# A change to a kernel

A Trainium2 kernel in raw Bass. Each change is traced through the code before it is run; then its result is given, and at the end why.

## The inputs

From the reference program:

~~~python
D_MODEL = 1024
BATCH = 1
SEQ = 512
DEPTH = 1
N_BRANCH = 4
BRANCH_WIDTH = D_MODEL // 4
HEAD_DIM = 64
N_HEADS_SB = BRANCH_WIDTH // HEAD_DIM
N_HEADS_FOX = BRANCH_WIDTH // HEAD_DIM
D_CONV_A = BRANCH_WIDTH
D_SB = N_HEADS_SB * HEAD_DIM
D_FOX = N_HEADS_FOX * HEAD_DIM
D_CONF = BRANCH_WIDTH
CONV_A_WIDTH = 3
CONF_WIDTH = 31
Q_BLOCK = 128
D_IN_PROJ = 3 * D_CONV_A + 3 * D_SB + 3 * D_FOX + N_HEADS_FOX + 2 * D_CONF
N_GROUPS = 4
EXPERTS_PER_GROUP = 8
N_EXPERTS = N_GROUPS * EXPERTS_PER_GROUP
TOP_K_IN_GROUP = 2
D_EXPERT = D_MODEL // 4
EPS = 1e-6
kernel_name = "hybrid_gated_mixers_hmoe"
_drawn_inputs = setup_inputs
def setup_inputs(seed: int = 0) -> dict:
    key = jax.random.key(seed)
    ks = jax.random.split(key, 24)
    f32 = jnp.float32
    def nrm(k, shape, fan_in):
        return jax.random.normal(k, shape, f32) * (fan_in ** -0.5)
    def gain(k, shape):
        return 1.0 + 0.02 * jax.random.normal(k, shape, f32)
    def small(k, shape):
        return 0.02 * jax.random.normal(k, shape, f32)
    return {
        "x": jax.random.normal(ks[0], (BATCH, SEQ, D_MODEL), f32),
        "mix_norm_g": gain(ks[1], (DEPTH, D_MODEL)),
        "w_in": nrm(ks[2], (DEPTH, D_MODEL, D_IN_PROJ), D_MODEL),
        "b_forget": jax.random.uniform(ks[3], (DEPTH, N_HEADS_FOX), f32, 1.0, 5.0),
        "conv_a_w": nrm(ks[4], (DEPTH, CONV_A_WIDTH, D_CONV_A), CONV_A_WIDTH),
        "conf_dw_w": nrm(ks[5], (DEPTH, CONF_WIDTH, D_CONF), CONF_WIDTH),
        "conf_dw_b": small(ks[6], (DEPTH, D_CONF)),
        "conf_ln_g": gain(ks[7], (DEPTH, D_CONF)),
        "conf_ln_b": small(ks[8], (DEPTH, D_CONF)),
        "w_branch": nrm(ks[9], (DEPTH, N_BRANCH, BRANCH_WIDTH, D_MODEL), BRANCH_WIDTH),
        "w_gate": nrm(ks[10], (DEPTH, N_BRANCH, D_MODEL, D_MODEL), D_MODEL),
        "b_gate": small(ks[11], (DEPTH, N_BRANCH, D_MODEL)),
        "w_out": nrm(ks[12], (DEPTH, D_MODEL, D_MODEL), D_MODEL),
        "ffn_norm_g": gain(ks[13], (DEPTH, D_MODEL)),
        "w_router_group": nrm(ks[14], (DEPTH, D_MODEL, N_GROUPS), D_MODEL),
        "w_router_expert": nrm(ks[15], (DEPTH, D_MODEL, N_GROUPS, EXPERTS_PER_GROUP), D_MODEL),
        "w_expert_gate": nrm(ks[16], (DEPTH, N_EXPERTS, D_MODEL, D_EXPERT), D_MODEL),
        "w_expert_up": nrm(ks[17], (DEPTH, N_EXPERTS, D_MODEL, D_EXPERT), D_MODEL),
        "w_expert_down": nrm(ks[18], (DEPTH, N_EXPERTS, D_EXPERT, D_MODEL), D_EXPERT),
        "final_norm_g": gain(ks[19], (D_MODEL,)),
    }
def setup_inputs(seed=0):
    import zlib
    import numpy as np
    out = dict(_drawn_inputs(seed))
    spreads = {}
    factors = {'conf_dw_b': 2.875,
     'conf_ln_g': 4.015,
     'conf_ln_b': 11.432,
     'b_gate': 5.959,
     'final_norm_g': 7.978,
     'ffn_norm_g': 3.2}
    for name, (base, spread) in spreads.items():
        noise = np.random.default_rng([zlib.crc32(name.encode()), seed]).standard_normal(out[name].shape)
        drawn = base * np.exp(spread * noise) if base else spread * noise
        out[name] = __import__('jax').numpy.asarray(drawn.astype(out[name].dtype))
    for name, factor in factors.items():
        out[name] = (out[name] * factor).astype(out[name].dtype)
    return out
~~~

## The kernel

This version passes the check below. Parts that the changes do not touch are left out, as marked.

~~~python
from contextlib import ExitStack
import numpy as np
import concourse.bass as bass
from concourse import mybir
from concourse.alu_op_type import AluOpType as ALU
ACT = mybir.ActivationFunctionType
AX = mybir.AxisListType
F32 = mybir.dt.float32
F32R = mybir.dt.float32r
BF16 = mybir.dt.bfloat16
I32 = mybir.dt.int32
class Steps:
    def __init__(self, eng, sem):
        self.eng, self.sem, self.n = eng, sem, 0
    def mark(self, ins):
        ins.then_inc(self.sem, 1)
        self.n += 1
        return self.n
    def done(self, n=None):
        self.eng.wait_ge(self.sem, self.n if n is None else n)
    def link(self, ins):
        self.mark(ins)
        self.done()
def hybrid_trunk(nc, x, mix_norm_g, w_in, b_forget, conv_a_w, conf_dw_w, conf_dw_b, conf_ln_g,
                 conf_ln_b, w_branch, w_gate, b_gate, w_out, ffn_norm_g, w_router_group,
                 w_router_expert, w_expert_gate, w_expert_up, w_expert_down, final_norm_g, out):
    P = 128
    T, D = x.shape[1], x.shape[2]
    NT = T // P
    KC = D // P
    NB = w_branch.shape[1]
    BW = w_branch.shape[2]
    BJ = BW // P
    NH = b_forget.shape[1]
    HD = BW // NH
    NE = w_expert_gate.shape[1]
# ... lines 37 to 68 left out
    xn_dram = nc.dram_tensor("xn_dram", (T, D), F32, kind="Internal").ap()
    y_dram = nc.dram_tensor("y_dram", (2 * T, D), F32, kind="Internal").ap()
    main = ExitStack()
    with main:
        def region():
            return ExitStack()
        def sb(ctx, name, shape, dt=F32):
            return ctx.enter_context(nc.sbuf_tensor(name, [P] + list(shape), dt))
        def sem(name):
# ... lines 78 to 84 stand in the diff
        maskb = sb(main, "maskb", [P], BF16)
        strictb = sb(main, "strictb", [P], BF16)
        oneb = sb(main, "oneb", [P], BF16)
        eps = sb(main, "eps", [1])
        stat = sb(main, "stat", [3, NT])
        gmix = sb(main, "gmix", [KC])
        NROW = CA_W + CF_W + 3
        ch = sb(main, "ch", [BJ, NROW])
# ... lines 93 to 98 left out
        wr = sb(main, "wr", [KC, NG + NE])
        gffn_t = sb(main, "gffn_t", [KC])
        sq_part = sb(main, "sq_part", [NT, CG])
        cw = sb(main, "cw", [2, NT])
        SLOT = P // 2
        NPAIR = NE // 2
        slots = sb(main, "slots", [NPAIR + 1], I32)
        toks = sb(main, "toks", [NPAIR + 1], I32)
# ... lines 107 to 112 stand in the diff
        causal_r = sb(main, "causal_r", [T], F32R)
        dq = sb(main, "dq", [NT, NH])
        small = sb(main, "small", [2, 5])
        mix = region()
        yh = sb(mix, "yh", [NB, BJ, T], F32R)
        yl = sb(mix, "yl", [NB, BJ, T], F32R)
        first = region()
        junk = sb(first, "junk", [D])
# ... lines 121 to 132 left out
        dcum = sb(mix, "dcum", [NH, T])
# ... lines 134 to 157 left out
        moe = region()
        UNIT_E = KC * FE
        NU = 16
        ring_d = sb(moe, "ring_d", [4, UNIT_E])
        x2 = sb(moe, "x2", [NT, D])
        ring_a = sb(moe, "ring_a", [2, UNIT_E])
        xg = sb(moe, "xg", [2, D])
# ... lines 165 to 182 left out
        ro = sb(moe, "ro", [2, NT, NE])
        rv = sb(moe, "rv", [NT, 2, NE], F32R)
        rs = sb(moe, "rs", [14, NT])
        rc = sb(moe, "rc", [5, NE])
        rank = sb(moe, "rank", [NT, 2])
        rmask = sb(moe, "rmask", [NT, NE], BF16)
        gfin = sb(moe, "gfin", [D])
        hot = sb(moe, "hot", [NT, 2, P], F32R)
        xT = sb(moe, "xT", [KC, P])
        act_g = sb(moe, "act_g", [FE])
# ... lines 193 to 198 stand in the diff
        S = {name: sem(name) for name in (
            "pool_step act_step dve_step consts small_in tabs_ready x0 x1 x2s x3 sq_done root xn_ready "
            "xt_psum xt_hi xt_ready raw0 raw1 br0 br1 hi_ready split_ready unit_used "
            "tabs_psum free_p0 free_p1 "
            "ln_in ln_mean ln_cent ln_sq ln_var ln_root ln_norm ln_act y_ready ya ya_hi ya_split bf_in ff_abs ff_ln "
            "fbc_ready dc_psum dc_out dq_psum dq_out "
            "z_psum sp_min sp_ln sp_max sp_mask acc_done w_exp w_mask o_hi o_split wv_done "
# ... lines 206 to 220 stand in the diff
            n = UNIT_OF[name]
            eng.wait_ge(proj_free[n % 2], 2 * (n // 2 + 1))
        STEPS = NH * NT
# ... lines 224 to 238 left out
            return h // per, (h % per) * HD
        BR0 = 4
# ... lines 241 to 258 stand in the diff
            for t in range(NT):
                sp_e.dma_start(xt[:, t, :], x_v[t]).then_inc(x_in[t], 16)
# ... lines 261 to 268 left out
            sp_e.dma_start(bf[:, :], b_forget.to_broadcast([P, NH])).then_inc(S["bf_in"], 16)
# ... lines 270 to 284 left out
            def load_expert(w, kind, e, c=0):
                slot, n = ring_at(c, w)
                src = (eg_v, eu_v, ed_v)[kind]
# ... lines 288 to 302 stand in the diff
                    s = (GATE0 + cg) % 2
                    sp_e.wait_ge(S["split_ready"], g * CG + LOOP0 + cg - 1)
# ... lines 305 to 307 left out
                                   w_branch_v[g, :, :, cg * UC:(cg + 1) * UC]).then_inc(br_full[s], 16)
                    if (g > 1 or cg >= 2) and early < EARLY:
# ... lines 310 to 315 stand in the diff
            sp_e.wait_ge(S["split_ready"], OUT0 - 1)
            halves = (raw_full[s], br_full[s])
            for n in range(2):
                c = slice(n * KC // 2, (n + 1) * KC // 2)
                sp_e.dma_start(raw[:, s, n * KC // 2 * UC:(n + 1) * KC // 2 * UC].rearrange("p (c n) -> p c n", c=KC // 2),
                               w_out_v[:, c, 0:UC]).then_inc(halves[n], 16)
# ... lines 322 to 328 left out
            for t in range(NT):
                sp_e.wait_ge(S["xn2_scaled"], t + 1)
                sp_e.dma_start(xn_dram[t * P:(t + 1) * P, :], xn2[:, t, :]).then_inc(S["xn_out"], 16)
            for w in range(AFTER_GATES + 1, AFTER_OUT):
                load_unit_no(w)
            sp_e.dma_start(gfin[:, :], final_norm_g.rearrange("(o d) -> o d", o=1).to_broadcast([P, D])).then_inc(S["gfin_in"], 16)
            sp_e.wait_ge(S["lg_ps"], 1)
            load_unit_no(AFTER_OUT)
# ... lines 337 to 372 stand in the diff
        def _(pool):
            st = Steps(pool, S["pool_step"])
            def select(t, cols, op, fill_v, base, step, mult, view=None):
                ap = t[:, 0:cols] if view is None else view
                return pool.affine_select(out=ap, in_=ap, compare_op=op, fill=fill_v, base=base,
                                          pattern=[[step, cols]], channel_multiplier=mult)
            for t, v in ((ident, 0.0), (causal, 1.0), (neg_tri, -1.0), (neg_one, -1.0), (avg, 1.0 / BW),
                         (maskb, 0.0), (strictb, 1.0), (oneb, 1.0), (eps, EPS)):
# ... lines 381 to 385 left out
            st.mark(pool.iota(row_no[:, :, :], pattern=[[2 * P, NT], [1, 2]], base=-UNUSED, channel_multiplier=2,
                              allow_small_or_imprecise_dtypes=True))
# ... lines 388 to 395 left out
            pool.sem_inc(S["consts"], 1)
# ... lines 397 to 399 left out
            for j in range(BJ):
                st.link(pool.tensor_scalar(axb[:, j, :], ca[:, j, 0:T], ch[:, j, 0:1], None, ALU.mult))
                for i in range(1, CA_W):
                    st.link(pool.tensor_scalar(gs[:, i % 2, :], ca[:, j, i:i + T], ch[:, j, i:i + 1], None, ALU.mult))
                    st.link(pool.tensor_tensor(axb[:, j, :], axb[:, j, :], gs[:, i % 2, :], ALU.add))
                pool.tensor_tensor(axb[:, j, :], axb[:, j, :], ab[:, j, :], ALU.mult).then_inc(S["ya"], 1)
            for j in range(BJ):
                pool.wait_ge(S["ya_hi"], j + 1)
                pool.tensor_tensor(yl[:, 0, j, :], axb[:, j, :], yh[:, 0, j, :].bitcast(F32), ALU.subtract).then_inc(S["ya_split"], 1)
            for n in range(STEPS):
                h, kt, q0 = stick_step(n)
                pool.wait_ge(S["sp_max"], n + 1)
# ... lines 412 to 417 stand in the diff
            last_token = pool.to_reg(T - 1)
# ... lines 419 to 467 stand in the diff
            def split_hi(u, n):
                s = u % 2
# ... lines 470 to 474 left out
                act.activation(wh[:, s, 0:n], raw[:, s, 0:n], ACT.Copy).then_inc(S["hi_ready"], 1)
            act.preload_act_table(ACT.Sqrt)
            for t in range(NT):
                act.wait_ge(x_in[t], 16)
                act.activation(junk[:, :], xt[:, t, :], ACT.Square, accum_out=stat[:, 0, t:t + 1]).then_inc(S["sq_done"], 1)
                act.wait_ge(S["sq_done"], t + 1)
                if t == 0:
                    act.wait_ge(S["consts"], 1)
                act.activation(stat[:, 1, t:t + 1], stat[:, 0, t:t + 1], ACT.Sqrt, bias=eps[:, 0:1], scale=1.0 / D).then_inc(S["root"], 1)
            act.wait_ge(S["g_in"], 32)
            for c in range(KC):
                act.wait_ge(S["xt_psum"], c + 1)
                act.activation(xh[:, c, :], bank[(c + 4) % 8][:, :], ACT.Copy, scale=gmix[:, c:c + 1]).then_inc(S["xt_hi"], 1)
# ... lines 488 to 490 left out
            def x_hi_part(k, part):
# ... lines 492 to 500 left out
                act.activation(wh[:, s, part_of], raw[:, s, part_of], ACT.Copy).then_inc(S["hi_ready" if part else "hi_part"], 1)
            split_hi(1, KC * PROJ[1][2])
            for u, (name, _, cols) in enumerate(PROJ):
# ... lines 504 to 506 left out
                if name in ("u", "ax", "ab", "sk", "fk"):
                    dst = {"u": cu[:, :, CF_W - 1:], "ax": axb, "ab": ab, "sk": k_s, "fk": k_f}[name]
                    for j in range(BJ):
                        act.activation(dst[:, j, :], pair[j][:, :], ACT.Copy).then_inc(free, 1)
# ... lines 511 to 513 left out
                elif name in ("sq", "fq"):
                    for j in range(BJ):
                        act.activation({"sq": q_s, "fq": q_f}[name][:, j, :], pair[j][:, :], ACT.Copy, scale=SCALE).then_inc(free, 1)
                elif name == "sv":
                    for j in range(2):
                        act.activation(sv[:, 2 * j:2 * j + 2, :], pair[j][:, :].rearrange("p (t n) -> p t n", t=2), ACT.Copy).then_inc(free, 1)
                elif name == "fv":
                    for t in range(NT):
                        ins = act.activation(fv[:, t, :], bank[4 + t][:, 0:BW], ACT.Copy)
# ... lines 523 to 557 left out
            for n in range(STEPS + 1):
                if n < STEPS:
# ... lines 560 to 565 left out
                    act.activation(gs[:, n % 2, :], bank[6 + n % 2][:, :], ACT.Identity, scale=-1.0,
                                   bias=bg_neg[:, g * KC + d:g * KC + d + 1]).then_inc(S["xg_neg"], 1)
# ... lines 568 to 572 left out
                    act.activation(lg[:, 0:m], lg[:, 0:m], ACT.Exp, bias=small[:, n % 2, 2:3],
                                   accum_out=small[:, n % 2, 3:4]).then_inc(S["l_exp"], 1)
# ... lines 575 to 578 left out
                    k, part = (n + 3) // 2, (n + 1) % 2
# ... lines 580 to 602 left out
            def gate_sigmoid(g, cg):
                for m in range(2):
# ... lines 605 to 607 left out
                    act.activation(gs[:, m, :], bank[m][:, :], ACT.Sigmoid,
                                   bias=bg[:, bass.ds(d, 1)]).then_inc(S["gate_mul"], 1)
            def gate_hi(g, cg):
# ... lines 611 to 614 left out
                act.activation(wh[:, s, :], raw[:, s, :], ACT.Copy).then_inc(S["hi_ready"], 1)
            act.wait_ge(S["xb_ps"], STEPS)
            act.wait_ge(S["xg_free"], STEPS)
# ... lines 618 to 622 left out
            for c in range(KC):
                act.wait_ge(S["h_add"], 2 * KC - (KC - 1 - c))
                act.activation(xh[:, c, :], hsum[:, c, :], ACT.Copy).then_inc(S["h_hi"], 1)
            def squares(cg):
                act.wait_ge(S["x2_ready"], 2 * (cg + 1))
                for t in range(NT):
                    if NT * cg + t >= 2:
                        act.wait_ge(S["sq2"], NT * cg + t - 1)
                    act.activation(bank[7][:, t % 2 * UC:(t % 2 + 1) * UC], x2[:, t, cg * UC:(cg + 1) * UC], ACT.Square,
                                   accum_out=sq_part[:, t, cg:cg + 1]).then_inc(S["sq2"], 1)
            def router_input(cg):
                c = 2 * cg
                act.wait_ge(S["xt2_ps"], c + 1)
                act.activation(xt2[:, c % 4, :], bank[4][:, :], ACT.Copy).then_inc(S["xt2_a"], 1)
# ... lines 637 to 645 left out
            act.activation(stat[:, 1, :], stat[:, 0, :], ACT.Sqrt, bias=eps[:, 0:1], scale=1.0 / D).then_inc(S["root2"], 1)
            router_input(CG - 1)
            act.wait_ge(S["recip2"], 1)
            for t in range(NT):
                act.activation(xn2[:, t, :], x2[:, t, :], ACT.Copy, scale=stat[:, 2, t:t + 1]).then_inc(S["xn2_scaled"], 1)
            act.wait_ge(S["lg_d"], 1)
            act.activation(rg[:, 3, :, :], rg[:, 2, :, :], ACT.Exp).then_inc(S["lg_act"], 1)
            act.wait_ge(S["lg_e"], 1)
# ... lines 654 to 670 stand in the diff
            with act.If(most > SLOT):
# ... lines 672 to 686 stand in the diff
            def stt(out_, a, s, b, o0, o1):
                return dve.scalar_tensor_tensor(out=out_, in0=a, scalar=s, in1=b, op0=o0, op1=o1)
            def lo(dst, src, hi):
                return dve.tensor_tensor(dst, src, hi.bitcast(F32), ALU.subtract)
# ... lines 691 to 694 left out
            def residual(cg):
                if cg == 0:
                    dve.wait_ge(S["x2_in"], 16 * NT)
                for b in range(2):
                    dve.wait_ge(S["out_ps"], 2 * cg + b + 1)
                    cols = slice(cg * UC, (cg + 1) * UC)
                    dve.tensor_tensor(x2[:, 2 * b:2 * b + 2, cols], x2[:, 2 * b:2 * b + 2, cols],
                                      bank[2 * (cg % 2) + b][:, :].rearrange("p (t n) -> p t n", t=2), ALU.add).then_inc(S["x2_ready"], 1)
# ... lines 703 to 706 left out
            for t in range(NT):
                dve.wait_ge(S["root"], t + 1)
                st.link(dve.reciprocal(stat[:, 2, t:t + 1], stat[:, 1, t:t + 1]))
                dve.tensor_scalar(xt[:, t, :], xt[:, t, :], stat[:, 2, t:t + 1], None, ALU.mult).then_inc(S["xn_ready"], 1)
            for c in range(KC):
                dve.wait_ge(S["xt_hi"], c + 1)
                stt(xl[:, c, :], bank[(c + 4) % 8][:, :], gmix[:, c:c + 1], xh[:, c, :].bitcast(F32), ALU.mult, ALU.subtract).then_inc(S["xt_ready"], 1)
# ... lines 714 to 716 left out
            def x_lo_part(k, part):
                s = (GATE0 + k) % 2
                dve.wait_ge(S["hi_ready" if part else "hi_part"], (GATE0 if part else 0) + k + 1)
                part_of = slice(part * HALF, (part + 1) * HALF)
                ins = lo(wl[:, s, part_of], raw[:, s, part_of], wh[:, s, part_of])
                if part:
                    ins.then_inc(S["split_ready"], 1)
# ... lines 724 to 745 left out
            for u, (name, _, cols) in enumerate(PROJ):
# ... lines 747 to 773 left out
                if name == "sk":
# ... lines 775 to 778 left out
                    for h in range(NH):
                        for n in range(2):
                            ins = dve.tensor_copy(fbc[n][:, h, :, :], ff_parts[:, n, :, h:h + 1].bitcast(F32).to_broadcast([P, NT, P]))
# ... lines 782 to 802 left out
            for n in range(STEPS + 1):
                if n < STEPS:
# ... lines 805 to 831 left out
                    k, part = (n + 3) // 2, (n + 1) % 2
# ... lines 833 to 916 left out
            def slot_hits():
                for t in range(NT):
                    for j in range(2):
                        ins = dve.tensor_scalar(hot[:, t, j, :], slot_no[:, :], rank[:, t, j:j + 1], None, ALU.is_equal)
                ins.then_inc(S["hot_ready"], 1)
            def slot_columns(n):
                table = bank[7][:, 256:256 + NE].rearrange("p (e h) -> p h e", h=2)
                for h in range(2):
                    half = slice(h * SLOT, (h + 1) * SLOT)
                    dve.tensor_scalar(slots[half, 0:NPAIR], table[half, h, :], float(UNUSED), None, ALU.add).then_inc(S["slots_in"], 1)
                dve.wait_ge(S["slots_in"], n)
                dve.tensor_scalar(toks[:, 0:NPAIR], slots[:, 0:NPAIR], 1, None, ALU.arith_shift_right).then_inc(S["idx_ready"], 1)
            slot_hits()
            dve.wait_ge(S["slot_ps"], 1)
            slot_columns(2)
            def x_out(E, b):
                dve.wait_ge(S["xt_ps"], E * 2 + (b + 1))
                dve.tensor_tensor(xT[:, 4 * b:4 * b + 4, :], bank[b][:, :].rearrange("p (c s) -> p c s", s=P),
                                  gffn_p[:, 4 * b:4 * b + 4].unsqueeze(2).to_broadcast([P, 4, P]), ALU.mult).then_inc(S["xe"], 1)
# ... lines 936 to 948 left out
            def overflow_column():
                dve.wait_ge(S["slot_ps"], 2)
                st.link(dve.tensor_tensor(rc[:, 1, :], bank[7][:, 256:256 + NE], rc[:, 3, :], ALU.mult))
                st.link(dve.reduce_sum(rs[:, 13, 0:1], rc[:, 1, :], AX.X))
                dve.tensor_scalar(slots[:, NPAIR:NPAIR + 1], rs[:, 13, 0:1], float(UNUSED), None, ALU.add).then_inc(S["slots_in"], 1)
                dve.wait_ge(S["slots_in"], 3)
                dve.tensor_scalar(toks[:, NPAIR:NPAIR + 1], slots[:, NPAIR:NPAIR + 1], 1, None, ALU.arith_shift_right).then_inc(S["over_ready"], 1)
            def combine_weights():
                dve.wait_ge(S["lg_act"], 1)
                st.link(dve.reduce_sum(rs[:, 6, :], rg[:, 3, :, :], AX.X))
                st.link(dve.reciprocal(rs[:, 7, :], rs[:, 6, :]))
                dve.wait_ge(S["lg_act"], 2)
                st.link(dve.tensor_scalar(rs[:, 8, :], rs[:, 5, :], 1.0, None, ALU.add))
# ... lines 962 to 989 stand in the diff
            most = dve.value_load(flag[0:1, 0:1], min_val=0, max_val=T)
# ... lines 991 to 1017 stand in the diff
                seq = []
                for lh, ll, rh, rlo in pairs:
                    seq += [(lh, rh), (lh, rlo), (ll, rh)]
                for n, (a, b) in enumerate(seq):
# ... lines 1022 to 1247 left out
            for t in range(NT):
                for t2 in range(t + 1):
                    nc.tensor.matmul(bank[7][:, t * NE:(t + 1) * NE], strictb[:, :] if t2 == t else oneb[:, :], rmask[:, t2, :], start=t2 == 0, stop=t2 == t)
            for t in range(NT):
                last = nc.tensor.matmul(bank[7][:, NT * NE:(NT + 1) * NE], oneb[:, :], rmask[:, t, :], start=t == 0, stop=t == NT - 1)
            last.then_inc(S["rank_ps"], 1)
            def slot_products():
# ... lines 1255 to 1262 stand in the diff
                    if k % 4 == 3:
# ... lines 1264 to 1276 stand in the diff
                    w_u = [loaded(h, 1).rearrange("p (c f) -> p c f", f=FE) for h in halves]
                    for k in range(KC):
                        if k % 4 == 0:
                            pe.wait_ge(S["xe"], E * 2 + (k // 4 + 1))
                        for m, w in enumerate((w_g, w_u)):
                            for h in halves:
                                half = slice(h * SLOT, (h + 1) * SLOT)
# ... lines 1284 to 1292 stand in the diff
                    for m in range(FE // P):
                        last = nc.tensor.transpose(bank[4][:, m * P:(m + 1) * P], hid[:, :].rearrange("p (n m) -> p m n", m=FE // P)[:, m, :], ident[:, :])
# ... lines 1295 to 1301 stand in the diff
                        for m in range(FE // P):
                            for h in halves:
                                half = slice(h * SLOT, (h + 1) * SLOT)
                                last = nc.tensor.matmul(bank[5 + b][half, :], hidT[:, m, half], w_d[h][:, m, b * T:(b + 1) * T],
                                                        start=m == 0, stop=m == FE // P - 1)
                        last.then_inc(S["y_ps"], 1)
            pe.wait_ge(S["hot_ready"], 1)
# ... lines 1309 to 1311 left out
            most = pe.value_load(flag[0:1, 0:1], min_val=0, max_val=T)
            with pe.If(most > SLOT):
                with pe.Fori(1, PASSES) as c:
# ... lines 1315 to 1320 stand in the diff
def kernel(**inputs):
    import concourse.bacc as _bacc
# ... lines 1323 to 1334 left out
~~~

## The check

Each version is built for the chip and then run in the instruction-level simulator with its race detector on. The run must end, and the outputs must be finite and agree with the reference within bounds. A version can fail by a data race, a semaphore race, a deadlock, NaN or inf, wrong values, a read of memory that it has not written, or a refusal by the build. The simulator fills memory that was never written with NaN and refuses most reads of bytes that still belong to an earlier tile.

## Change 1, to the kernel above

~~~diff
--- before.py
+++ after.py
@@ -78,7 +78,10 @@
             return main.enter_context(nc.semaphore(name))
         ident = sb(main, "ident", [P])
         identb = sb(main, "identb", [P], BF16)
-        causal = sb(main, "causal", [T])
+        early = region()
+        causal = sb(early, "causal", [T])
+        early.close()
+        tok_no = sb(main, "tok_no", [T])
         neg_tri = sb(main, "neg_tri", [P])
         neg_one = sb(main, "neg_one", [P])
         avg = sb(main, "avg", [P])
@@ -107,6 +110,9 @@
         flag = sb(main, "flag", [1], I32)
         fullest = sb(main, "fullest", [1], I32)
         gffn_p = sb(main, "gffn_p", [KC])
+        w_last = sb(main, "w_last", [1])
+        tok_last = sb(main, "tok_last", [1])
+        rvw = sb(main, "rvw", [NT, 2, 2])
         bg_neg = sb(main, "bg_neg", [NB * KC])
         ff = sb(main, "ff", [4, NT, NH])
         ff_parts = sb(main, "ff_parts", [2, NT, NH], F32R)
@@ -193,6 +199,9 @@
         hid = sb(moe, "hid", [FE])
         hidT = sb(moe, "hidT", [FE // P, P])
         ye = sb(moe, "ye", [2, D])
+        pick = sb(moe, "pick", [T], F32R)
+        yeh = sb(moe, "yeh", [D], F32R)
+        yel = sb(moe, "yel", [D], F32R)
         moe.close()
         yt = ring_d[:, :, :].rearrange("p s n -> p (s n)").rearrange("p (t j n) -> p t j n", t=NT, j=2)
         bank = [main.enter_context(nc.psum_tensor(f"bank{i}", [P, T], F32)) for i in range(8)]
@@ -206,15 +215,15 @@
             "l_psum l_max l_bias l_exp l_norm pt_psum pt_out fo_psum fo_hi fo_split "
             "hi_part xg_ps xg_neg xg_min xg_ln xg_max xg_exp xb_ps xg_free gate_ps br_ps gate_free gate_mul h_add h_hi h_split out_ps x2_in x2_ready "
             "g_in wr_in sq2 root2 xn_out xt2_ps xt2_a xt2_b lg_ps sq2_sum recip2 gfin_in wr_ready slots_in flag_ready lg_act lg_d lg_e m_ready rank_ps "
-            "hot_ready slot_ps idx_ready over_ready xn2_scaled rank_ready turns gf0 gf1 xt_ps xe gu_done silu hid_r "
+            "hot_ready slot_ps idx_ready over_ready xn2_scaled rank_ready turns gf0 gf1 w_in w_ps pick_ready y_hi y_lo y_zero xt_ps xe gu_done silu hid_r "
             "ht_ps ht_out y_ps y_a y_b sc0 sc1 er0 er1 er2 er3 er4 er5 er6 er7 er8 er9 er10 er11 er12 er13 er14 er15 "
-            "yq0 yq1 yq2 yq3 fin_scaled recip3 fin_last comb sq3 root3 fin out_done").split()}
+            "c_ps fin_last comb comb_in out_done").split()}
         x_in = [S["x0"], S["x1"], S["x2s"], S["x3"]]
         raw_full, br_full = [S["raw0"], S["raw1"]], [S["br0"], S["br1"]]
         proj_free = [S["free_p0"], S["free_p1"]]
         ring_full = [S[f"er{n}"] for n in range(NU)]
         g_full, scattered = [S["gf0"], S["gf1"]], [S["sc0"], S["sc1"]]
-        y_in = [[x_in[n], S[f"yq{n}"]] for n in range(NT)]
+        y_in = x_in
         N_SMALL = 16 * 7
         UNIT_OF = {name: n for n, (name, _, _) in enumerate(PROJ)}
         def evacuated(eng, name):
@@ -241,18 +250,33 @@
         UPE = 3
         UPP = 2 * UPE
         PASSES = T // SLOT
+        OVER = 7
+        LAST = NPAIR
         UNITS0 = NPAIR * UPP + UPE
-        POOL_TILES = NT // 2
-        def turn_no(c, p):
-            return p if isinstance(c, int) else c * NPAIR + (p + 1)
+        LAST_BANKS = ((0, 1), (2, 3), (5, 6), (4, 7))
+        def turn_no(c, i):
+            return i if isinstance(c, int) else c * NPAIR + (i + 1)
+        def pair_at(c, i):
+            if not isinstance(c, int) or i < OVER:
+                return i
+            return None if i == OVER else i - 1
         def ring_at(c, w):
             if isinstance(c, int):
                 return w % NU, w // NU + 1
             return (UNITS0 + w) % NU, c * (NPAIR * UPP // NU) + ((UNITS0 + w) // NU + 1 - NPAIR * UPP // NU)
-        def unit_no(p, half, kind):
-            if p == NPAIR:
-                return p * UPP + kind
-            return p * UPP + (2 * half + kind if kind < 2 else 4 + half)
+        def unit_no(c, i, half, kind):
+            if isinstance(c, int) and i == OVER:
+                return i * UPP + kind
+            first = i * UPP - (UPE if isinstance(c, int) and i > OVER else 0)
+            return first + (2 * half + kind if kind < 2 else 4 + half)
+        def units_of(c):
+            found = []
+            for i in range(NPAIR + 1 if isinstance(c, int) else NPAIR):
+                if pair_at(c, i) is None:
+                    found += [(i, kind, None) for kind in range(UPE)]
+                else:
+                    found += [(i, kind, 2 * pair_at(c, i) + half) for half, kind in ((0, 0), (0, 1), (1, 0), (1, 1), (0, 2), (1, 2))]
+            return found
         block = main.enter_context(nc.Block())
         @block.sync
         def _(sp_e):
@@ -288,15 +312,14 @@
                 view = src[e] if isinstance(e, int) else src[bass.ds(e, 1)].rearrange("o p n -> (o p) n")
                 sp_e.dma_start(raw_slots[slot], view).then_inc(ring_full[slot], 16)
             def load_unit_no(w, c=0):
-                p, k = w // UPP, w % UPP
-                half, kind = (k // 2, k % 2) if k < 4 else (k - 4, 2)
-                load_expert(w, kind, 2 * p + half, c)
+                i, kind, e = units_of(c)[w]
+                load_expert(w, kind, e, c)
             def wait_reuse(c, w):
-                p, k = (w - NU) // UPP, (w - NU) % UPP
-                if k < 4:
-                    sp_e.wait_ge(S["gu_done"], turn_no(c, p) + 1)
+                i, kind, e = units_of(c)[w - NU]
+                if kind < 2:
+                    sp_e.wait_ge(S["gu_done"], turn_no(c, i) + 1)
                 else:
-                    sp_e.wait_ge(S["y_ps"], turn_no(c, p) * 2 + 2)
+                    sp_e.wait_ge(S["y_ps"], turn_no(c, i) * 2 + 2)
             early = 0
             for g in range(1, NB - 1):
                 for cg in range(CG):
@@ -310,6 +333,7 @@
                         sp_e.wait_ge(S["fo_psum"], STEPS)
                         load_unit_no(early)
                         early += 1
+            sp_e.wait_ge(S["y_zero"], 16 * 2 * NT)
             for t in range(NT):
                 sp_e.dma_start(x2[:, t, :], x_v[t]).then_inc(S["x2_in"], 16)
             s = OUT0 % 2
@@ -337,36 +361,40 @@
             sp_e.wait_ge(S["xn_out"], 16 * NT)
             for w in range(AFTER_OUT + 1, NU):
                 load_unit_no(w)
-            for w in range(NU, NPAIR * UPP):
+            over_unit = unit_no(0, OVER, 0, 0)
+            for w in range(NU, UNITS0):
+                if w == over_unit:
+                    sp_e.wait_ge(S["over_ready"], 1)
+                    e_over = sp_e.value_load(fullest[0:1, 0:1], min_val=0, max_val=NE - 1)
                 wait_reuse(0, w)
-                load_unit_no(w)
-            sp_e.wait_ge(S["over_ready"], 1)
-            e_over = sp_e.value_load(fullest[0:1, 0:1], min_val=0, max_val=NE - 1)
-            for k in range(UPE):
-                wait_reuse(0, NPAIR * UPP + k)
-                load_expert(NPAIR * UPP + k, k, e_over)
+                if over_unit <= w < over_unit + UPE:
+                    load_expert(w, w - over_unit, e_over)
+                else:
+                    load_unit_no(w)
+            y_v = y_dram.rearrange("(t p j) d -> t p j d", p=P, j=2)
+            def load_results():
+                for t in range(NT):
+                    for j in range(2):
+                        sp_e.dma_start(yt[:, t, j, :], y_v[t, :, j, :]).then_inc(y_in[t], 16)
+            for s in range(2):
+                sp_e.wait_ge(scattered[s], 16 * (NPAIR // 2))
+            load_results()
             sp_e.wait_ge(S["flag_ready"], 1)
             most = sp_e.value_load(flag[0:1, 0:1], min_val=0, max_val=T)
             with sp_e.If(most > SLOT):
                 with sp_e.Fori(1, PASSES) as c:
                     sp_e.wait_ge(S["y_ps"], c * (2 * NPAIR) + 2)
+                    sp_e.wait_ge(S["comb_in"], NT)
                     for w in range(NPAIR * UPP):
                         if w >= NU:
                             wait_reuse(c, w)
                         load_unit_no(w, c)
                 for s in range(2):
-                    sp_e.wait_ge(scattered[s], 16 * (NPAIR // 2 * PASSES + 1 - s))
-            for s in range(2):
-                sp_e.wait_ge(scattered[s], 16 * (NPAIR // 2 + 1 - s))
-            y_v = y_dram.rearrange("(t p j) d -> t p j d", p=P, j=2)
+                    sp_e.wait_ge(scattered[s], 16 * (NPAIR // 2 * PASSES))
+                sp_e.wait_ge(S["comb_in"], NT)
+                load_results()
             for t in range(NT):
-                for j in range(2):
-                    sp_e.dma_start(yt[:, t, j, :], y_v[t, :, j, :]).then_inc(y_in[t][j], 16)
-            for t in range(NT):
-                if t < POOL_TILES:
-                    sp_e.wait_ge(S["fin"], t + 1)
-                else:
-                    sp_e.wait_ge(S["fin_last"], t + 1 - POOL_TILES)
+                sp_e.wait_ge(S["fin_last"], t + 1)
                 sp_e.dma_start(out_v[t], yt[:, t, 0, :]).then_inc(S["out_done"], 16)
             sp_e.wait_ge(S["out_done"], 16 * NT)
         @block.gpsimd
@@ -412,6 +440,11 @@
                 select(None, P, ALU.is_gt, 0.0, 0, 1, -1, view=sp[:, kt, q0:q0 + P]).then_inc(S["sp_mask"], 1)
                 pool.wait_ge(S["w_exp"], n + 1)
                 select(None, P, ALU.is_gt, 0.0, 0, 1, -1, view=wts[:, q0:q0 + P]).then_inc(S["w_mask"], 1)
+            pool.wait_ge(S["fo_psum"], STEPS)
+            st.mark(pool.iota(tok_no[:, :], pattern=[[1, T]], base=0, channel_multiplier=0, allow_small_or_imprecise_dtypes=True))
+            st.link(pool.memset(dcum[:, 0:2, :], 0.0))
+            for n in range(2 * NT):
+                pool.dma_start(y_dram[n * P:(n + 1) * P, :], dcum[:, 0:2, :].rearrange("p h t -> p (h t)")).then_inc(S["y_zero"], 16)
             pool.wait_ge(S["h_split"], KC)
             st.link(pool.memset(xg[:, :, :], 0.0))
             pool.wait_ge(S["xn_out"], 16 * NT)
@@ -419,49 +452,51 @@
             last_row = pool.to_reg(2 * T - 1)
             def turn():
                 pool.sem_inc(S["turns"], 1)
-            def rows_of(p):
-                return P if p < NPAIR else SLOT
-            def gather(p, s):
-                n = rows_of(p)
-                pool.indirect_dma_start(out=xg[0:n, s, :], out_offset=None, in_=xn_dram[:, :],
-                                        in_offset=bass.IndirectOffsetOnAxis(ap=toks[0:n, p:p + 1], axis=0),
+            def rows_of(c, i):
+                return slice(0, SLOT if pair_at(c, i) is None else P)
+            def column_of(c, i):
+                p = pair_at(c, i)
+                return slice(NPAIR, NPAIR + 1) if p is None else slice(p, p + 1)
+            def gather(c, i, s):
+                n, p = rows_of(c, i), column_of(c, i)
+                pool.indirect_dma_start(out=xg[n, s, :], out_offset=None, in_=xn_dram[:, :],
+                                        in_offset=bass.IndirectOffsetOnAxis(ap=toks[n, p], axis=0),
                                         bounds_check=last_token, oob_is_err=False).then_inc(g_full[s], 16)
-            def scatter(p, s):
-                n = rows_of(p)
-                pool.indirect_dma_start(out=y_dram[:, :], out_offset=bass.IndirectOffsetOnAxis(ap=slots[0:n, p:p + 1], axis=0),
-                                        in_=ye[0:n, s, :], in_offset=None, bounds_check=last_row,
+            def scatter(c, i, s):
+                n, p = rows_of(c, i), column_of(c, i)
+                pool.indirect_dma_start(out=y_dram[:, :], out_offset=bass.IndirectOffsetOnAxis(ap=slots[n, p], axis=0),
+                                        in_=ye[n, s, :], in_offset=None, bounds_check=last_row,
                                         oob_is_err=False).then_inc(scattered[s], 16)
             def expert_pass(c):
                 first = c if isinstance(c, int) else 1
-                last = NPAIR + 1 if isinstance(c, int) else NPAIR
+                turns = NPAIR + 1 if isinstance(c, int) else NPAIR
                 pool.wait_ge(S["idx_ready"], c + 1)
                 turn()
-                for p in range(2):
-                    gather(p, (p + first) % 2)
-                for p in range(last):
-                    E, s = turn_no(c, p), (p + first) % 2
-                    if p + 2 < last:
-                        if p + 2 == NPAIR:
+                for i in range(2):
+                    gather(c, i, (i + first) % 2)
+                for i in range(turns):
+                    E, s = turn_no(c, i), (i + first) % 2
+                    if i + 2 < turns:
+                        if pair_at(c, i + 2) is None:
                             pool.wait_ge(S["over_ready"], 1)
                         pool.wait_ge(S["xt_ps"], E * 2 + 2)
                         turn()
-                        gather(p + 2, s)
-                    pool.wait_ge(S["y_a"], E + 1)
-                    turn()
-                    pool.wait_ge(S["y_b"], E + 1)
-                    turn()
-                    scatter(p, s)
+                        gather(c, i + 2, s)
+                    if isinstance(c, int) and i == 0:
+                        pool.wait_ge(S["y_zero"], 16 * 2 * NT)
+                        turn()
+                    if not (isinstance(c, int) and i == LAST):
+                        pool.wait_ge(S["y_a"], E + 1)
+                        turn()
+                        pool.wait_ge(S["y_b"], E + 1)
+                        turn()
+                        scatter(c, i, s)
             expert_pass(0)
             pool.wait_ge(S["flag_ready"], 1)
             most = pool.value_load(flag[0:1, 0:1], min_val=0, max_val=T)
             with pool.If(most > SLOT):
                 with pool.Fori(1, PASSES) as c:
                     expert_pass(c)
-            for t in range(POOL_TILES):
-                pool.wait_ge(S["fin_scaled"], t + 1)
-                if t == 0:
-                    pool.wait_ge(S["gfin_in"], 16)
-                pool.tensor_tensor(yt[:, t, 0, :], yt[:, t, 0, :], gfin[:, :], ALU.mult).then_inc(S["fin"], 1)
         @block.scalar
         def _(act):
             st = Steps(act, S["act_step"])
@@ -654,17 +689,22 @@
             act.activation(rs[:, 5, :], rs[:, 4, :], ACT.Exp).then_inc(S["lg_act"], 1)
             def expert_pass(c):
                 first = c if isinstance(c, int) else 1
-                for p in range(NPAIR + 1 if isinstance(c, int) else NPAIR):
-                    E, s = turn_no(c, p), (p + first) % 2
+                for i in range(NPAIR + 1 if isinstance(c, int) else NPAIR):
+                    E, s = turn_no(c, i), (i + first) % 2
                     act.wait_ge(S["gu_done"], E + 1)
                     act.activation(act_g[:, :], bank[2][:, 0:FE], ACT.Silu).then_inc(S["silu"], 1)
                     act.wait_ge(S["ht_ps"], E + 1)
                     act.activation(hidT[:, :, :], bank[4][:, 0:FE].rearrange("p (m s) -> p m s", s=P), ACT.Copy).then_inc(S["ht_out"], 1)
-                    if not isinstance(c, int) or p >= 2:
-                        n = p // 2 * 16 if isinstance(c, int) else c * (NPAIR // 2 * 16) + (p + 1) // 2 * 16
-                        act.wait_ge(scattered[s], n)
-                    act.wait_ge(S["y_ps"], E * 2 + 1)
-                    act.activation(ye[:, s, 0:T], bank[5][:, :], ACT.Copy).then_inc(S["y_a"], 1)
+                    if isinstance(c, int) and i == LAST:
+                        for b in range(2):
+                            act.wait_ge(S["y_ps"], E * 2 + b + 1)
+                            act.activation(yeh[:, b * T:(b + 1) * T], bank[5 + b][:, :], ACT.Copy, scale=w_last[:, 0:1]).then_inc(S["y_hi"], 1)
+                        act.sem_inc(S["y_a"], 1)
+                    else:
+                        if not isinstance(c, int) or i >= 2:
+                            act.wait_ge(scattered[s], c * (NPAIR // 2 * 16) + i // 2 * 16)
+                        act.wait_ge(S["y_ps"], E * 2 + 1)
+                        act.activation(ye[:, s, 0:T], bank[5][:, :], ACT.Copy).then_inc(S["y_a"], 1)
             expert_pass(0)
             act.wait_ge(S["flag_ready"], 1)
             most = act.value_load(flag[0:1, 0:1], min_val=0, max_val=T)
@@ -672,15 +712,11 @@
                 with act.Fori(1, PASSES) as c:
                     expert_pass(c)
             act.preload_act_table(ACT.Sqrt)
-            for t in range(NT + 1):
-                if t < NT:
-                    act.wait_ge(S["comb"], t + 1)
-                    act.activation(yt[:, t, 0, :], x2[:, t, :], ACT.Square, accum_out=stat[:, 0, t:t + 1]).then_inc(S["sq3"], 1)
-                    act.wait_ge(S["sq3"], t + 1)
-                    act.activation(stat[:, 1, t:t + 1], stat[:, 0, t:t + 1], ACT.Sqrt, bias=eps[:, 0:1], scale=1.0 / D).then_inc(S["root3"], 1)
-                if 1 <= t <= POOL_TILES:
-                    act.wait_ge(S["recip3"], t)
-                    act.activation(yt[:, t - 1, 0, :], x2[:, t - 1, :], ACT.Copy, scale=stat[:, 2, t - 1:t]).then_inc(S["fin_scaled"], 1)
+            for t in range(NT):
+                act.wait_ge(S["comb"], t + 1)
+                act.activation(yt[:, t, 1, :], yt[:, t, 0, :], ACT.Square, accum_out=stat[:, 0, t:t + 1]).then_inc(S["sq_done"], 1)
+                act.wait_ge(S["sq_done"], NT + t + 1)
+                act.activation(stat[:, 1, t:t + 1], stat[:, 0, t:t + 1], ACT.Sqrt, bias=eps[:, 0:1], scale=1.0 / D).then_inc(S["root"], 1)
         @block.vector
         def _(dve):
             st = Steps(dve, S["dve_step"])
@@ -962,28 +998,55 @@
                 st.link(dve.reciprocal(rs[:, 9, :], rs[:, 8, :]))
                 st.link(dve.tensor_tensor(cw[:, 0, :], rs[:, 9, :], rs[:, 7, :], ALU.mult))
                 st.link(dve.tensor_tensor(cw[:, 1, :], cw[:, 0, :], rs[:, 5, :], ALU.mult))
+                for j in range(2):
+                    ins = dve.tensor_tensor(rvw[:, :, j, :], ro[:, j, :, NE - 2:NE], cw[:, j, :].unsqueeze(2).to_broadcast([P, NT, 2]), ALU.mult)
+                    ins.then_inc(S["w_in"], 1)
+            def last_pair_weights():
+                dve.wait_ge(S["w_ps"], 1)
+                for h in range(2):
+                    half = slice(h * SLOT, (h + 1) * SLOT)
+                    st.mark(dve.tensor_copy(w_last[half, :], bank[7][half, 320 + h:321 + h]))
+            def last_pair_rows():
+                st.link(dve.tensor_copy(tok_last[:, :], toks[:, NPAIR - 1:NPAIR]))
+                dve.tensor_scalar(pick[:, :], tok_no[:, :], tok_last[:, 0:1], None, ALU.is_equal).then_inc(S["pick_ready"], 1)
+            def gather_results(n):
+                for t in range(NT):
+                    dve.wait_ge(y_in[t], 16 + 32 * n)
+                    st.link(stt(yt[:, t, 0, :], yt[:, t, 0, :], cw[:, 0, t:t + 1], x2[:, t, :], ALU.mult, ALU.add))
+                    st.link(stt(yt[:, t, 0, :], yt[:, t, 1, :], cw[:, 1, t:t + 1], yt[:, t, 0, :], ALU.mult, ALU.add))
+                    dve.sem_inc(S["comb_in"], 1)
             def expert_pass(c):
                 first = c if isinstance(c, int) else 1
-                last = NPAIR + 1 if isinstance(c, int) else NPAIR
+                turns = NPAIR + 1 if isinstance(c, int) else NPAIR
                 for b in range(2):
                     x_out(turn_no(c, 0), b)
-                for p in range(last):
-                    E, s = turn_no(c, p), (p + first) % 2
-                    if isinstance(c, int) and p == 0:
+                for i in range(turns):
+                    E, s = turn_no(c, i), (i + first) % 2
+                    if isinstance(c, int) and i == 0:
+                        combine_weights()
+                    if isinstance(c, int) and i == 1:
+                        last_pair_weights()
                         overflow_hits()
-                        combine_weights()
-                    if isinstance(c, int) and p == 1:
+                    if isinstance(c, int) and i == 2:
                         overflow_column()
+                        last_pair_rows()
                     dve.wait_ge(S["silu"], E + 1)
                     dve.tensor_tensor(hid[:, :], act_g[:, :], bank[2][:, FE:2 * FE], ALU.mult).then_inc(S["hid_r"], 1)
-                    if p + 1 < last:
+                    if i + 1 < turns:
                         for b in range(2):
                             x_out(E + 1, b)
-                    if not isinstance(c, int) or p >= 2:
-                        n = p // 2 * 16 if isinstance(c, int) else c * (NPAIR // 2 * 16) + (p + 1) // 2 * 16
-                        dve.wait_ge(scattered[s], n)
-                    dve.wait_ge(S["y_ps"], E * 2 + 2)
-                    dve.tensor_copy(ye[:, s, T:2 * T], bank[6][:, :]).then_inc(S["y_b"], 1)
+                    if isinstance(c, int) and i == LAST:
+                        gather_results(1)
+                        for b in range(2):
+                            dve.wait_ge(S["y_hi"], b + 1)
+                            stt(yel[:, b * T:(b + 1) * T], bank[5 + b][:, :], w_last[:, 0:1], yeh[:, b * T:(b + 1) * T].bitcast(F32),
+                                ALU.mult, ALU.subtract).then_inc(S["y_lo"], 1)
+                        dve.sem_inc(S["y_b"], 1)
+                    else:
+                        if not isinstance(c, int) or i >= 2:
+                            dve.wait_ge(scattered[s], c * (NPAIR // 2 * 16) + i // 2 * 16)
+                        dve.wait_ge(S["y_ps"], E * 2 + 2)
+                        dve.tensor_copy(ye[:, s, T:2 * T], bank[6][:, :]).then_inc(S["y_b"], 1)
             dve.wait_ge(S["g_in"], 32)
             expert_pass(0)
             dve.wait_ge(S["flag_ready"], 1)
@@ -991,27 +1054,26 @@
             with dve.If(most > SLOT):
                 with dve.Fori(1, PASSES) as c:
                     for s in range(2):
-                        dve.wait_ge(scattered[s], c * (NPAIR // 2 * 16) + 16 * (1 - s))
+                        dve.wait_ge(scattered[s], c * (NPAIR // 2 * 16))
                     slot_hits()
                     dve.wait_ge(S["slot_ps"], c + 2)
                     slot_columns(c * 2 + 3)
                     expert_pass(c)
                     dve.tensor_scalar(rank[:, :, :], rank[:, :, :], float(-SLOT), None, ALU.add).then_inc(S["rank_ready"], 1)
                     dve.wait_ge(S["rank_ready"], c)
+                gather_results(2)
             dve.wait_ge(S["gfin_in"], 16)
             for t in range(NT + 1):
                 if t < NT:
-                    dve.wait_ge(y_in[t][0], 32)
-                    st.link(stt(x2[:, t, :], yt[:, t, 0, :], cw[:, 0, t:t + 1], x2[:, t, :], ALU.mult, ALU.add))
-                    dve.wait_ge(y_in[t][1], 16)
-                    stt(x2[:, t, :], yt[:, t, 1, :], cw[:, 1, t:t + 1], x2[:, t, :], ALU.mult, ALU.add).then_inc(S["comb"], 1)
+                    dve.wait_ge(S["c_ps"], t + 1)
+                    for b in range(2):
+                        ins = dve.tensor_tensor(yt[:, t, 0, b * T:(b + 1) * T], yt[:, t, 0, b * T:(b + 1) * T], bank[LAST_BANKS[t][b]][:, :], ALU.add)
+                    ins.then_inc(S["comb"], 1)
                 if t >= 1:
                     u = t - 1
-                    dve.wait_ge(S["root3"], t)
-                    dve.reciprocal(stat[:, 2, u:u + 1], stat[:, 1, u:u + 1]).then_inc(S["recip3"], 1)
-                    if u >= POOL_TILES:
-                        dve.wait_ge(S["recip3"], t)
-                        stt(yt[:, u, 0, :], x2[:, u, :], stat[:, 2, u:u + 1], gfin[:, :], ALU.mult, ALU.mult).then_inc(S["fin_last"], 1)
+                    dve.wait_ge(S["root"], NT + t)
+                    st.link(dve.reciprocal(stat[:, 2, u:u + 1], stat[:, 1, u:u + 1]))
+                    stt(yt[:, u, 0, :], yt[:, u, 0, :], stat[:, 2, u:u + 1], gfin[:, :], ALU.mult, ALU.mult).then_inc(S["fin_last"], 1)
         @block.tensor
         def _(pe):
             def passes(dst, pairs, start=True, stop=True):
@@ -1255,8 +1317,14 @@
                 for n in range(2 * NT):
                     last = nc.tensor.matmul(bank[7][:, 256:256 + NE], hot[:, n // 2, n % 2, :], rv[:, n // 2, n % 2, :], start=n == 0, stop=n == 2 * NT - 1)
                 last.then_inc(S["slot_ps"], 1)
-            def x_transposes(c, p, s):
-                pe.wait_ge(g_full[s], (p // 2 + 1) * 16 if isinstance(c, int) else c * (NPAIR // 2 * 16) + ((p + 1) // 2 + 1) * 16)
+            def weight_products():
+                pe.wait_ge(S["w_in"], 2)
+                for n in range(2 * NT):
+                    last = nc.tensor.matmul(bank[7][:, 320:322], hot[:, n // 2, n % 2, :].bitcast(F32), rvw[:, n // 2, n % 2, :],
+                                            start=n == 0, stop=n == 2 * NT - 1)
+                last.then_inc(S["w_ps"], 1)
+            def x_transposes(c, i, s):
+                pe.wait_ge(g_full[s], (i // 2 + 1) * 16 if isinstance(c, int) else c * (NPAIR // 2 * 16) + ((i + 1) // 2 + 1) * 16)
                 for k in range(KC):
                     last = nc.tensor.transpose(bank[k // 4][:, (k % 4) * P:(k % 4 + 1) * P],
                                                xg[:, s, :].rearrange("p (n c) -> p c n", c=KC)[:, k, :], ident[:, :])
@@ -1264,13 +1332,13 @@
                         last.then_inc(S["xt_ps"], 1)
             def expert_pass(c):
                 first = c if isinstance(c, int) else 1
-                last_p = NPAIR + 1 if isinstance(c, int) else NPAIR
+                turns = NPAIR + 1 if isinstance(c, int) else NPAIR
                 x_transposes(c, 0, first % 2)
-                for p in range(last_p):
-                    E = turn_no(c, p)
-                    halves = range(2 if p < NPAIR else 1)
+                for i in range(turns):
+                    E = turn_no(c, i)
+                    halves = range(1 if pair_at(c, i) is None else 2)
                     def loaded(half, kind):
-                        slot, n = ring_at(c, unit_no(p, half, kind))
+                        slot, n = ring_at(c, unit_no(c, i, half, kind))
                         pe.wait_ge(ring_full[slot], n * 16)
                         return raw_slots[slot]
                     w_g = [loaded(h, 0).rearrange("p (c f) -> p c f", f=FE) for h in halves]
@@ -1284,9 +1352,11 @@
                                 last = nc.tensor.matmul(bank[2][half, m * FE:(m + 1) * FE], xT[:, k, half], w[h][:, k, :],
                                                         start=k == 0 and m == 0, stop=k == KC - 1, skip_group_check=True)
                     last.then_inc(S["gu_done"], 1)
-                    if p + 1 < last_p:
-                        x_transposes(c, p + 1, (p + 1 + first) % 2)
-                    if isinstance(c, int) and p == 0:
+                    if i + 1 < turns:
+                        x_transposes(c, i + 1, (i + 1 + first) % 2)
+                    if isinstance(c, int) and i == 0:
+                        weight_products()
+                    if isinstance(c, int) and i == 1:
                         pe.wait_ge(S["hot_ready"], 2)
                         slot_products()
                     pe.wait_ge(S["hid_r"], E + 1)
@@ -1295,7 +1365,7 @@
                     last.then_inc(S["ht_ps"], 1)
                     w_d = [loaded(h, 2).rearrange("p (m n) -> p m n", m=FE // P) for h in halves]
                     pe.wait_ge(S["ht_out"], E + 1)
-                    if not isinstance(c, int) or p >= 1:
+                    if not isinstance(c, int) or i >= 1:
                         pe.wait_ge(S["y_a"], E)
                         pe.wait_ge(S["y_b"], E)
                     for b in range(2):
@@ -1315,6 +1385,15 @@
                     pe.wait_ge(S["hot_ready"], c + 2)
                     slot_products()
                     expert_pass(c)
+            pe.wait_ge(S["pick_ready"], 1)
+            pe.wait_ge(S["y_hi"], 2)
+            for t in range(NT):
+                for b in range(2):
+                    if t == 0:
+                        pe.wait_ge(S["y_lo"], b + 1)
+                    for n, part in enumerate((yeh, yel)):
+                        last = nc.tensor.matmul(bank[LAST_BANKS[t][b]][:, :], pick[:, t * P:(t + 1) * P], part[:, b * T:(b + 1) * T], start=n == 0, stop=n == 1)
+                last.then_inc(S["c_ps"], 1)
 _INS = ["x", "mix_norm_g", "w_in", "b_forget", "conv_a_w", "conf_dw_w", "conf_dw_b", "conf_ln_g", "conf_ln_b",
         "w_branch", "w_gate", "b_gate", "w_out", "ffn_norm_g", "w_router_group", "w_router_expert",
         "w_expert_gate", "w_expert_up", "w_expert_down", "final_norm_g"]
~~~

### Trace

1. The hunks, in order.
- Allocation: `tok_no` [T] takes the bytes of `causal`. `w_last`, `tok_last` and `rvw` join main; `pick`, `yeh` and `yel` join `moe`.
- Semaphores: `w_in w_ps pick_ready y_hi y_lo y_zero c_ps comb_in` enter. The `yq*`, `fin*`, `recip3`, `sq3` and `root3` names leave, except `fin_last`. `y_in = x_in`.
- Unit maps: the overflow turn moves to index 7 and pair 15 to index 16.
- SP: new load order, a `y_zero` wait before `x2`, and `load_results` before the optional passes.
- Pool: iota of `tok_no`, zero fill of `y_dram` from `dcum`, no scatter on turn 16, final multiply removed.
- ACT: turn 16 writes `yeh`; the final loop squares `yt`.
- DVE: weights, `pick`, `gather_results`, `yel`, final additions from PSUM.
- PE: `weight_products` into bank 7 columns 320:322, and closing products over all banks.

2. Ring numbering. `units_of(0)` has 7*6 + 3 + 9*6 = 99 entries, equal to `UNITS0`. `unit_no(0, 7, 0, 0)` is 42, turn 8 starts at 48-3 = 45, and turn 16 at 96-3 = 93. These match the list positions. Unit 42 reuses unit 26, a turn 4 entry of kind 0. SP waits `over_ready` first, which DVE gives at turn 2 and which needs no unit past 17. No cycle there.

3. Scatter counts. In pass 0, slot 0 scatters at 0,2..14 and slot 1 at 1,3..15, eight each, so 128 on both. SP waits `16 * (NPAIR // 2)` = 128. ACT at turn 2 waits 16, at turn 9 waits 64, and at turn 15 waits 112, each the exact earlier count. In pass c turn 0 uses slot 1 and waits 128c, and turn 2 waits 128c+16. Gathers in pass 0 are nine on slot 0 and eight on slot 1. Pass 1 turn 1 on slot 0 waits 128+32 = 160, ten gathers, which is right.

4. Can `load_results` overwrite weights that turn 16 still needs? `yt` lies on `ring_d`, four of sixteen slots. Units 93..98 occupy slots 13,14,15,0,1,2. The scatters of turns 14 and 15 require `y_ps` of those turns, so slots 3..12 are spent. The map from slot number to `ring_d` is left out. `ring_d` starts `moe` and covers 32 KiB, the size of `yh` plus `yl`, which stay live through the branch work, so the first early slots are unlikely to be it. The printed lines show no conflict.

5. Semaphore reuse. `x_in[t]` holds 16 from the load of x; two result DMAs bring 48, and `16 + 32 * n` with n=1 is 48. The Trainium skill says that only the full count shows all data landed when DMAs share a semaphore, and the full count is waited. A second load brings 80. `sq_done` and `root` stand at NT = 4 beforehand, and the new waits are 5..8.

6. Zero fill. `dcum[:, 0:2, :]` is 1024 floats, one row of D. Eight DMAs cover 1024 rows and give 128. The memset follows `fo_psum` at `STEPS`, when FoX is over. SP waits 128 before loading `x2`. Whether some other late buffer lies over `dcum` depends on left-out lines. The first scatter waits `y_zero` at i == 0, so DRAM writes are ordered. `tok_no` is also written after `fo_psum`, and `causal` belongs to the earlier phase.

7. Weights. `combine_weights` increments `w_in` once per j, giving 2, and PE waits 2. DVE reaches it before its turn 0 `silu` wait and needs only older `lg_act` values, so PE does not stall. PE reads `hot` from the first hits; DVE rewrites `hot` in `overflow_hits` only after `w_ps`. The result row is the slot, and column 320+h is expert 30+h. `w_last[half]` takes its own half, so all 128 rows are written. `start` clears bank 7 bits but leaves data, and no group there is open. PE's next bank 7 write waits `hot_ready` 2, behind the copies in DVE's FIFO.

8. `pick`. `toks[:, 15]` is copied to fp32 and linked before use as a scalar. `tok_no` is complete through Pool's `st.link`, then gather, `g_full` and `xt_ps`. Row s of `pick` has a one at its token, and unused rows exceed T-1. As lhsT it gives [token, D]. A token that picked both experts of the pair gets both rows added. Unused slots have weight 0 on finite data, since `xg` is zeroed. Their `y_dram` rows stay 0, so nothing is counted twice.

9. Turn 16. Does DVE block the machine by running `gather_results(1)` first? It needs scatters 14 and 15 and the SP loads; SP has already issued units up to 98, whose reuse waits name turns up to 14. PE needs only `hid_r`, given before. ACT waits `y_ps` 33 and 34. No cycle. DVE reads bank 5 after `y_hi` 1 while ACT may read bank 6; these are different banks.

10. Do `act.sem_inc(S["y_a"], 1)` and its `y_b` twin fire before the reads finish? They are sequencer increments, so yes in principle. The later waiters are PE and Pool, in an overflow pass. On PE that pass first waits `hot_ready`, issued by DVE behind its `yel` instructions, which waited `y_hi` 2. That order covers both engines. The two `comb_in` increments follow `st.link`.

11. Closing products. PE waits `y_hi` 2, then `y_lo` 1 and 2 during t = 0. Banks 0 and 1 were read by `x_out`, bank 2 by `silu` and `hid`, bank 4 by `hidT`, all before those values. Banks 5 and 6 are written at t = 2, after `y_lo` 2. Bank 7's reads are far earlier. Each product is [128,128] by [128,512], one bank. `yeh` plus `yel` restores the precision.

12. Final loop. DVE adds into `yt[:, t, 0]`, and `comb` orders ACT's square into the dead `yt[:, t, 1]`. `root` then orders the reciprocal, which is linked, and the in-place scaling; `fin_last` orders the store. With overflow, `load_results` runs again after `comb_in` 4 and the sums restart from an untouched `x2`.

13. Space grows by 10 KiB in `moe` plus small columns; the total cannot be formed from the printed lines. Operands are legal: GpSimd touches no PSUM, and DVE takes one PSUM tensor per instruction.

14. No fault follows from the printed lines. The riskiest access is the result load into `ring_d` during turn 16, closed by the two scatter waits at 128 together with the slot numbers of units 93..98. A pass is forecast, with the remaining doubt in the unseen slot map and overlays.

Verdict before the run: it passes the check (chance of passing: 77 in 100).

### Result

The version deadlocked.

~~~text
DeadlockException: Deadlock detected!
simulate(): machine quiescent with 22 timeline(s) still parked — deadlock:
  core 0 I-2311: parked on SemWait { wait: SyncWait { sync_type: semaphore, id: 251, ant_name: Some("comb"), wait_mode: sem_ge_imm, wait_value: Some(3), wait_reg: None }, receive_overhead_ns: 8 }
  core 0 I-3820: parked on SemWait { wait: SyncWait { sync_type: semaphore, id: 102, ant_name: Some("dve_step"), wait_mode: sem_ge_imm, wait_value: Some(199), wait_reg: None }, receive_overhead_ns: 7 }
[cut]
~~~

## Trying a fix

ACT is parked on `comb` at 3, its t = 2 wait; DVE is parked on `dve_step` at 199. DVE has given `comb` 2 and stands at t = 1, u = 0, behind the linked reciprocal. `Steps` counts while the code is built. The new `gather_results(2)` inside `dve.If(most > SLOT)` adds 2 * NT = 8 links to `st.n`; when the branch is skipped, none of their increments happens. The reciprocal then waits for 8 more than `dve_step` can hold, likely 191 against 199, since earlier lines are left out. The count after the branch must not depend on it. A separate semaphore for the final reciprocals supplies that on both paths, while links inside a taken branch remain exact. No other printed branch holds a link. The rest of the message is cut.

~~~diff
--- before.py
+++ after.py
@@ -218,5 +218,5 @@
             "hot_ready slot_ps idx_ready over_ready xn2_scaled rank_ready turns gf0 gf1 w_in w_ps pick_ready y_hi y_lo y_zero xt_ps xe gu_done silu hid_r "
             "ht_ps ht_out y_ps y_a y_b sc0 sc1 er0 er1 er2 er3 er4 er5 er6 er7 er8 er9 er10 er11 er12 er13 er14 er15 "
-            "c_ps fin_last comb comb_in out_done").split()}
+            "c_ps fin_last recip3 comb comb_in out_done").split()}
         x_in = [S["x0"], S["x1"], S["x2s"], S["x3"]]
         raw_full, br_full = [S["raw0"], S["raw1"]], [S["br0"], S["br1"]]
@@ -1073,5 +1073,6 @@
                     u = t - 1
                     dve.wait_ge(S["root"], NT + t)
-                    st.link(dve.reciprocal(stat[:, 2, u:u + 1], stat[:, 1, u:u + 1]))
+                    dve.reciprocal(stat[:, 2, u:u + 1], stat[:, 1, u:u + 1]).then_inc(S["recip3"], 1)
+                    dve.wait_ge(S["recip3"], t)
                     stt(yt[:, u, 0, :], yt[:, u, 0, :], stat[:, 2, u:u + 1], gfin[:, :], ALU.mult, ALU.mult).then_inc(S["fin_last"], 1)
         @block.tensor
~~~

The reciprocal for u = t - 1 is increment t of `recip3`, so each wait equals the exact count whether or not the overflow branch ran. `comb` 3 and 4 then follow. The change dropped nine semaphores and added eight, so one more restores the former total. No space is added. The remaining risk is a fault hidden behind the stall: the last tiles, DVE's additions from banks 4 to 7, or the values themselves. Chance of passing: 86 in 100.

The patched version passed the check.

The run confirms that the final loop no longer stalls, and that the outputs agree on the path it took; the patched version was not run on a chip. That the overflow branch was skipped is inferred, so `gather_results(2)` stays untested. The patch cures the fault, and the reciprocal is still waited for before its use. The 191 needs no left-out line: `gather_results(1)` ended with a satisfied wait for its own count, and all of DVE's lines from there to the reciprocal are printed, so that count was 199 - 1 - 8 = 190.

One printed place still needs mending on the taken path. The last turn of the last overflow pass reads `bank[5]` on ACT and `bank[6]` on DVE after its `y_ps`. PE's closing products write both banks at t = 2, and their waits on `y_hi` and `y_lo` were met in pass 0. PE needs to be ordered behind both reads, for example by waits on `y_a` and `y_b` for that last turn, and the patch adds none.

## Why change 1 failed

`self.n += 1` in `mark` runs at build time, while the semaphore rises only when the instruction executes. A constant wait after a branch must therefore be reachable on both paths. Before the change no printed `st.link` stood inside the branch, so both paths gave the same count. A chip would hang as well, because by the code's own arithmetic no instruction supplies the missing eight. With the branch taken the counts would agree (not run).

The trace in hindsight. Step 12 went wrong. It says that `root` orders "the reciprocal, which is linked", and treats "With overflow" as a separate case. It never compared the value that the link waits for with what `dve_step` can hold when the branch is skipped, though the lines for the difference of eight were all printed. So step 14 is also false where it says that no fault follows from the printed lines, and the access it calls the riskiest is not the one that failed.

The removed final loop used `S["recip3"]` with explicit counts, to which the patched version returns, and the loop inside the branch uses `rank_ready` with a count from `c`. The `st.link(stt(x2[:, t, :], ...))` of the earlier final loop came after the branch.

Step 10 also speaks of "two `comb_in` increments"; one call of `gather_results` makes four. Its point that they follow the link's wait holds. Step 11 is false for the taken branch where it puts the bank reads "all before those values": the overflow passes read the banks again after `y_hi` 2 and `y_lo` 2, and for banks 5 and 6 nothing orders the last of those reads before the closing products. The ring and scatter counts of steps 2 and 3 recount correctly, but they do not bear on this hang.

To carry over. When a change puts a helper with a build-time semaphore counter inside a runtime branch, compute the next wait on that semaphore after the branch for both the taken and the skipped path.
